# A change to a kernel

A Trainium2 kernel in raw Bass. Each change is traced through the code before it is run; then its result is given, and at the end why.

## The inputs

From the reference program:

~~~python
D_MODEL = 1024
BATCH = 1
SEQ = 256
DEPTH = 2
CHUNK = 64
Q_BLOCK = 128
CONV_DIM = D_MODEL // 2
CONV_WIDTH = 3
HG_HEADS = 4
HG_DK = 128
HG_DV = (D_MODEL // 2) // HG_HEADS
HG_FDIM = HG_HEADS * HG_DK
HG_WIDTH = HG_HEADS * HG_DV
SB_HEADS = 16
SB_HEAD_DIM = D_MODEL // SB_HEADS
SB_WIDTH = SB_HEADS * SB_HEAD_DIM
D_FF = 4 * D_MODEL
N_EVEN = (DEPTH + 1) // 2
N_ODD = DEPTH // 2
AB_IN = 3 * CONV_DIM + 2 * HG_FDIM + 2 * HG_WIDTH
AB_MIX = CONV_DIM + HG_WIDTH
AB_SPLITS = [CONV_DIM, 2 * CONV_DIM, 3 * CONV_DIM,
             3 * CONV_DIM + HG_FDIM, 3 * CONV_DIM + 2 * HG_FDIM,
             3 * CONV_DIM + 2 * HG_FDIM + HG_WIDTH]
EPS = 1e-6
SSM_GROUP = 16
N_GROUPS = D_MODEL // SSM_GROUP
SSM_STATE = 64
N_HEADS = 16
HEAD_DIM = D_MODEL // N_HEADS
ATTN_DIM = N_HEADS * HEAD_DIM
D_FF_2 = 4 * D_MODEL
N_A_LAYERS = DEPTH // 2
N_B_LAYERS = DEPTH - N_A_LAYERS
RMS_EPS = 1e-6
DT_MIN = 1e-3
DT_MAX = 1e-1
_drawn_inputs = setup_inputs
def setup_inputs(seed=0):
    out = dict(first_inputs(seed))
    for name, value in second_inputs(seed + 1).items():
        if name != "x":
            out[name + "_2"] = value
    return out
def setup_inputs(seed=0):
    import zlib
    import numpy as np
    out = dict(_drawn_inputs(seed))
    spreads = {}
    factors = {'norm_mix': 4.422,
     'norm_mlp': 20.273,
     'hg_norm': 64.0,
     'lb_logits': 6.332,
     'q_norm': 200.0,
     'k_norm': 200.0,
     'mix_norm_2': 60.011,
     'ssm_log_dt_2': 27.096,
     'ssm_a_re_2': 64.0,
     'ssm_a_im_2': 24.896,
     'ssm_b_re_2': 36.504,
     'ssm_b_im_2': 34.632,
     'ssm_c_re_2': 35.336,
     'ssm_c_im_2': 35.848,
     'kv_norm_2': 57.532,
     'mlp_norm_2': 31.239,
     'w_qkv': 5.119,
     'w_out_c': 5.06,
     'b_f_2': 7.678}
    for name, (base, spread) in spreads.items():
        noise = np.random.default_rng([zlib.crc32(name.encode()), seed]).standard_normal(out[name].shape)
        drawn = base * np.exp(spread * noise) if base else spread * noise
        out[name] = __import__('jax').numpy.asarray(drawn.astype(out[name].dtype))
    for name, factor in factors.items():
        out[name] = (out[name] * factor).astype(out[name].dtype)
    return out
~~~

## The kernel

This version passes the check below. Parts that the changes do not touch are left out, as marked.

~~~python
from contextlib import ExitStack
import numpy as np
import concourse.bass as bass
from concourse import mybir
F32 = mybir.dt.float32
F32R = mybir.dt.float32r
I32 = mybir.dt.int32
ALU = mybir.AluOpType
ACT = mybir.ActivationFunctionType
AX = mybir.AxisListType
P = 128
D = 1024
S = 256
KT = D // P
FF = 4 * D
CW = 2 * P
NB = S // P
EPS = 1e-6
UNITS = 6 * D // P
START_GROUPS = 4
ADA_COLS = 7 * 512 + P
MLP_CHUNKS = FF // CW
HG_HEADS = 4
HEADS = 16
HD = D // HEADS
ARENA = 24576
# ... lines 27 to 37 left out
PARAM_COLS = [("c", KT), ("ada_b", 2 * UNITS), ("norm_mix", 2 * KT), ("norm_mlp", 2 * KT), ("lb", 12),
              ("hg_norm", 4), ("conv_w", 12), ("q_norm", 1), ("k_norm", 1), ("mix_norm_2", 2 * KT),
              ("mlp_norm_2", 2 * KT), ("kv_norm_2", KT), ("final_norm_2", KT), ("ssm_d", KT), ("b_f", 1)]
Q_IN, Q_V0, Q_OUT0, Q_MLP0 = 0, 12, 14, 18
Q_QK, Q_V1, Q_OUT1, Q_MLP1 = 50, 58, 62, 66
# ... lines 43 to 48 stand in the diff
        self.sem = ctx.enter_context(nc.semaphore(name))
        self.name, self.table, self.n = name, table, 0
    def mark(self, *key):
        self.n += 1
        self.table[(self.name,) + key] = self.n
        return self.sem, 1
    def at(self, *key):
        return self.sem, self.table.get((self.name,) + key, 1)
    def last(self):
        return self.sem, self.n
# ... lines 59 to 64 left out
def write(nc, p, out, table):
    ctx = ExitStack()
    with ctx:
        pe, vec, act, pool, sp = nc.tensor, nc.vector, nc.scalar, nc.gpsimd, nc.sync
        def sb(name, shape, dt=F32):
            return ctx.enter_context(nc.sbuf_tensor(name, shape, dt))
# ... lines 71 to 79 left out
        stage = [sb(f"w_stage{s}", [P, 2048]) for s in range(2)]
        whi = [sb(f"w_hi{s}", [P, 2048], F32R) for s in range(2)]
        wlo = [sb(f"w_lo{s}", [P, 2048], F32R) for s in range(2)]
        ada = sb("ada_stage", [P, 4, KT * P])
        ada_rows = sb("ada_rows", [P, 4, P])
        cpad = sb("c_padded", [P, KT, 32])
        mod = sb("mod", [P, 2 * UNITS])
        ident = sb("ident", [P, P])
# ... lines 88 to 93 stand in the diff
        jt = sb("rotate", [P, P])
        rstd = sb("rstd", [P, S])
        gain = sb("gain", [P, KT])
        small = sb("small", [P, 64])
        arena = sb("arena", [P, ARENA])
# ... lines 99 to 104 left out
        PS = ctx.enter_context(nc.psum_tensor("PS", [P, 4096], F32))
        act_y = act_a
        par = {}
# ... lines 108 to 111 left out
        def bank(b, n=512):
            return PS[:, b * 512:b * 512 + n]
# ... lines 114 to 122 left out
        par_here, par2_here, x_here = sem("params_here"), sem("params2_here"), sem("x_here")
# ... lines 124 to 126 left out
        pool_step = signal("gpsimd_step")
        w_lo = signal("w_lo_ready")
        vec_mod = signal("modulation_ready")
        vec_norm = signal("vector_norm_step")
        vec_out = signal("vector_evacuated")
        vec_mlp = signal("vector_mlp_step")
        vec_mix = signal("vector_mixer_step")
# ... lines 134 to 136 left out
        act_out = signal("scalar_evacuated")
        act_mlp = signal("scalar_mlp_step")
        act_mix = signal("scalar_mixer_step")
        w_used = signal("w_used")
        ada_read = signal("ada_stage_read")
# ... lines 142 to 144 left out
        pe_mix = signal("tensor_mixer_step")
        sgn, nsgn = small[:, 40:41], small[:, 41:42]
        u0, vt0 = carve(24 * S, NB * 512)
        u0 = u0.rearrange("p (m t) -> p m t", m=24)
        vt0 = vt0.rearrange("p (b n) -> p b n", b=NB)
# ... lines 150 to 155 left out
        vt2 = vt2.rearrange("p (b n) -> p b n", b=NB)
        squares0 = arena[:, 0:KT * S].rearrange("p (k t) -> p k t", k=KT)
        masks = [arena[:, ARENA - 1024 + n * P:ARENA - 1024 + (n + 1) * P] for n in range(8)]
        adaf = ada[:].rearrange("p s n -> p (s n)")
        squares_ssm = adaf[:, 2048:4096].rearrange("p (k t) -> p k t", k=KT)
# ... lines 161 to 166 stand in the diff
            pool.memset(eps[:], EPS)
            pool.memset(one[:], 1.0)
            pool.memset(halfpi[:], float(np.pi / 2)).then_inc(*pool_step.mark())
            pool.wait_ge(*pool_step.last())
            pool.affine_select(out=ident[:], in_=ident[:], compare_op=ALU.not_equal, fill=1.0, base=0,
# ... lines 172 to 174 left out
            pool.wait_ge(*pool_step.last())
            pool.affine_select(out=jt[:], in_=jt[:], compare_op=ALU.not_equal, fill=1.0, base=64,
                               pattern=[[-1, P]], channel_multiplier=1).then_inc(*pool_step.mark())
            pool.wait_ge(*pool_step.last())
            pool.memset(blk[0:64, 0:64], 1.0 / HD).then_inc(*pool_step.mark())
            pool.wait_ge(*pool_step.last())
            pool.memset(blk[64:128, 64:128], 1.0 / HD).then_inc(*consts.mark())
            pool.wait_ge(*consts.last())
# ... lines 183 to 202 left out
            pool.tensor_copy(masks[7], ident[:]).then_inc(*pool_step.mark("masks"))
# ... lines 204 to 211 left out
        def sync_group(g):
            for kh in range(2):
# ... lines 214 to 221 left out
                sp.dma_start(t.rearrange("p (a n) -> p a n", a=4), src).then_inc(here, 16)
        def pe_group(g, row_bank=7):
            if g >= START_GROUPS + 1:
                pe.wait_ge(*ada_row.at(g - 1))
            for kh in range(2):
                t, here, n = ada_slot(g, kh)
                t = t.rearrange("p (a k n) -> p a k n", a=4, k=4)
                pe.wait_ge(here, 16 * n)
                for k in range(4):
                    for a in range(4):
                        m = pe.matmul(PS[32 * a:32 * a + 32, row_bank * 512:row_bank * 512 + P],
                                      cpad[:, 4 * kh + k, :], t[:, a, k, :], start=kh == 0 and k == 0,
                                      stop=kh == 1 and k == 3, skip_group_check=True, tile_position=(0, 32 * a))
                m.then_inc(*ada_read.mark(2 * (g - START_GROUPS) + kh))
        def act_rows(g, row_bank=7):
            act.wait_ge(*ada_read.at(2 * (g - START_GROUPS) + 1))
# ... lines 238 to 250 stand in the diff
            vec.scalar_tensor_tensor(gain[:], scale_cols, 1.0, g, ALU.add, ALU.mult).then_inc(
                *vec_norm.mark(j, "gain"))
            vec.wait_ge(*vec_norm.last())
        def act_prep(q):
            s = q % 2
            act.wait_ge(w_here[s], 16 * (q // 2 + 1))
            if q >= 2:
                act.wait_ge(*w_used.at(q - 2))
            for h in range(2):
                c = slice(h * 1024, (h + 1) * 1024)
                act.activation(whi[s][:, c], stage[s][:, c], ACT.Copy).then_inc(*w_hi.mark(q, h))
        def vec_prep(q):
            s = q % 2
            for h in range(2):
                c = slice(h * 1024, (h + 1) * 1024)
                vec.wait_ge(*w_hi.at(q, h))
                vec.tensor_tensor(wlo[s][:, c], stage[s][:, c], whi[s][:, c].bitcast(F32),
                                  ALU.subtract).then_inc(*w_lo.mark(q, h))
        def pe_up(q, o_of, token_major=False, wide=False, lo_of=None, norm=None, free=False):
            s = q % 2
            wh = whi[s][:].rearrange("p (k n) -> p k n", k=KT)
            wl = wlo[s][:].rearrange("p (k n) -> p k n", k=KT)
            h_hi, h_lo = (hh_wide, hl_wide) if wide else (hh, hl)
            pe.wait_ge(*w_lo.at(q, 0))
            for t in range(2):
                o, c = o_of(t), slice(t * P, (t + 1) * P)
                for k in range(KT):
                    if t == 0 and k == KT // 2:
                        pe.wait_ge(*w_lo.at(q, 1))
                    if t == 0 and lo_of is not None:
                        pe.wait_ge(*lo_of(k))
                    for n, (w, a) in enumerate(((wh, h_hi), (wh, h_lo), (wl, h_hi))):
                        first, last = k == 0 and n == 0, k == KT - 1 and n == 2
                        if token_major:
                            m = pe.matmul(o, a[:, k, c], w[:, k, :], start=first, stop=last)
                        else:
                            m = pe.matmul(o, w[:, k, c], a[:, k, :], start=first, stop=last)
                    if t == 1 and free and k < KT - 1:
                        m.then_inc(*h_free.mark(q, k))
                if t == 1:
                    m.then_inc(*w_used.mark(q))
                if norm is not None:
                    (pe_strips, pe_sum)[t](norm)
        def half_bank(q):
            return lambda t: PS[:, q % 2 * 512 + t * S:q % 2 * 512 + (t + 1) * S]
        def pe_gemm(q0, n, evacuated, token_major=False, lo_of=None, norm=None, after=None, free=False):
            for i in range(n):
                q = q0 + i
                if i >= 2:
                    pe.wait_ge(*evacuated(q - 2))
                pe_up(q, half_bank(q), token_major, lo_of=lo_of if i == 0 else None,
                      norm=norm if i == 0 else None, free=free and i == n - 1)
                if after is not None and i in after:
                    after[i]()
        def act_copies(q0, n, dst, token_major=False, scale=None, before_last=None):
            for i in range(n):
                q = q0 + i
                act_prep(q + 1)
                if i == n - 1 and before_last is not None:
                    before_last()
                act.wait_ge(*w_used.at(q))
                if scale is not None:
                    for b in range(NB):
                        m = act.activation(dst[:, b, i * CW:(i + 1) * CW], bank(q % 2)[:, b * S:(b + 1) * S],
                                           ACT.Copy, scale=scale[:, b:b + 1])
                else:
                    o = dst[:, :, i * CW:(i + 1) * CW] if token_major else dst[:, 2 * i:2 * i + 2, :]
                    m = act.activation(o, bank(q % 2).rearrange("p (a t) -> p a t", a=2), ACT.Copy)
                m.then_inc(*act_out.mark(q))
        def vec_scaled(q0, n, dst, scale=None, before=None, after=None):
# ... lines 321 to 360 left out
        def added(j, q0):
            return lambda q: vec_norm.at(j, "x", 2 * (q - q0) + 1)
        def preps(prep, q0, n):
            for q in range(q0, q0 + n):
                prep(q + 1)
# ... lines 366 to 448 left out
        def pe_mlp(l, j, groups=None, between=None):
# ... lines 450 to 461 left out
            def down(q, c):
# ... lines 463 to 465 left out
                pe.wait_ge(*vec_mlp.at(l, c, "lo"))
                for kk in range(2):
                    pe.wait_ge(*w_lo.at(q, kk))
                    a_h, a_l = ah[:, kk * S:(kk + 1) * S], al[:, kk * S:(kk + 1) * S]
                    for n in range(KT):
                        cc = slice(n * P, (n + 1) * P)
                        for i, (w, a) in enumerate(((wh, a_h), (wh, a_l), (wl, a_h))):
                            m = pe.matmul(PS[:, n * S:(n + 1) * S], w[:, kk, cc], a,
                                          start=c == 0 and kk == 0 and n % 2 == 0 and i == 0, stop=False,
                                          skip_group_check=True)
                m.then_inc(*w_used.mark(q))
            if l < 2:
                pe.wait_ge(*vec_norm.at(j, "shift lo"))
            up(q0, 0)
            for c in range(MLP_CHUNKS):
# ... lines 481 to 491 stand in the diff
            q0 = MLP_AT[l]
            def square(c):
                act.wait_ge(*vec_mlp.at(l, c, "evacuated"))
                if l < 2:
# ... lines 496 to 499 left out
                    act.wait_ge(*act_mlp.last())
                act.activation(act_a[:], act_a[:], ACT.Square).then_inc(*act_mlp.mark(l, c, "squared"))
            def split(c, q_before):
                act.wait_ge(*w_used.at(q_before))
                act.wait_ge(*act_mlp.at(l, c, "squared"))
                act.activation(ah[:], act_a[:], ACT.Copy).then_inc(*act_mlp.mark(l, c, "hi"))
# ... lines 506 to 509 left out
            for c in range(MLP_CHUNKS - 1):
                q = q0 + 2 * c + 1
                split(c, q - 1)
# ... lines 513 to 520 stand in the diff
            split(MLP_CHUNKS - 1, q - 1)
            if q + 1 < TOTAL:
                act_prep(q + 1)
        def vec_mlp_program(l, j, between=None):
            q0 = MLP_AT[l]
            a2 = act_a[:].rearrange("p (a t) -> p a t", a=2)
            def evacuate(q, c):
                vec.wait_ge(*w_used.at(q))
                if c:
                    vec.wait_ge(*vec_mlp.at(l, c - 1, "lo"))
# ... lines 531 to 537 left out
            def split(c):
                vec.wait_ge(*act_mlp.at(l, c, "hi"))
                vec.tensor_tensor(al[:], act_a[:], ah[:].bitcast(F32), ALU.subtract).then_inc(
# ... lines 541 to 556 left out
        def vec_mlp_end(l, j, gate, g=None):
            vec.wait_ge(*w_used.at(MLP_AT[l] + 2 * MLP_CHUNKS - 1))
            for n in range(KT + 2):
                if n < KT:
                    vec.scalar_tensor_tensor(x[:, n, :], PS[:, n * S:(n + 1) * S],
                                             gate[:, n:n + 1] if gate is not None else one[:],
                                             x[:, n, :], ALU.mult, ALU.add).then_inc(*vec_norm.mark(j, "x", n))
                if n >= 2 and g is not None:
                    vec_tile_lo(j, n - 2, g)
        def act_mlp_end(j, g):
            for k in range(KT):
# ... lines 568 to 575 stand in the diff
        sc0h = sc0.rearrange("p (h t) -> p h t", h=HG_HEADS)
        sc1h = sc1[:, 0:512].rearrange("p (h t) -> p h t", h=HG_HEADS)
        hqf = u0[:, 12:16, :].rearrange("p h t -> p (h t)")
        hg_ex = small[:, 28:40]
# ... lines 580 to 651 stand in the diff
            lb, oml, tmp, ex = small[:, 16:20], small[:, 20:24], small[:, 24:28], hg_ex
            vec.tensor_tensor(tmp, lg[:, 0:4], lg[:, 4:8], ALU.max).then_inc(*vec_mix.mark())
# ... lines 654 to 661 stand in the diff
            settle()
            vec.tensor_tensor(tmp, tmp, ex[:, 8:12], ALU.add).then_inc(*vec_mix.mark())
            settle()
            vec.reciprocal(tmp, tmp).then_inc(*vec_mix.mark())
# ... lines 666 to 679 stand in the diff
                for b, dst in ((0, sc0h[:, :, 0:P]), (1, sc1h)):
# ... lines 681 to 688 stand in the diff
                def seg(t):
                    return t.rearrange("p (n a c) -> p n a c", a=2, c=c)
                left_total = seg(pre)[:, :, 0, c - 1:c].to_broadcast([P, n, c])
                right_total = seg(pre)[:, :, 1, c - 1:c].to_broadcast([P, n, c])
                settle()
                if lev >= 2:
                    vec.wait_ge(*pe_mix.at("hgrn scores", lev - 2))
                vec.tensor_tensor(seg(q_)[:, :, 1, :], seg(hqf)[:, :, 1, :], seg(pre)[:, :, 1, :],
# ... lines 697 to 745 stand in the diff
                                  ALU.subtract).then_inc(*vec_mix.mark("hgrn lo", m))
        def qkv_bank(i, t):
# ... lines 748 to 754 stand in the diff
                if i >= 2:
                    pe.wait_ge(*act_out.at(q - 2))
                width = S + 2 if i < 8 else S
# ... lines 758 to 768 stand in the diff
                if i == 0:
                    act_part(2)
                    act_root(2)
                if i == 7:
                    for k in range(KT):
                        act.wait_ge(*vec_norm.at(2, "normed", k))
                        act_wait_free(q, k)
                        act.activation(hh[:, k, :], xn[:, k, :], ACT.Identity, bias=shift[:, k:k + 1]).then_inc(
                            *act_norm.mark(2, "hi in full", k))
                if i < 8:
                    act.wait_ge(*vec_out.at(q))
                    for t in range(2):
                        o = qk1[:, 2 * i + t, :]
                        m = act.activation(o, o, ACT.Identity, bias=shift_out(i)[:, t:t + 1])
                else:
# ... lines 784 to 791 stand in the diff
                vec_prep(q + 1)
                if i == 0:
                    vec_rstd(2)
                if i == 7:
                    for k in range(KT):
                        vec.wait_ge(*act_norm.at(2, "hi in full", k))
                        vec.scalar_tensor_tensor(hl[:, k, :], xn[:, k, :], shift[:, k:k + 1],
                                                 hh[:, k, :].bitcast(F32), ALU.add, ALU.subtract).then_inc(
                            *vec_norm.mark(2, "lo in full", k))
                if i < 8:
                    vec.wait_ge(*w_used.at(q))
# ... lines 803 to 810 left out
        def pe_attend_out(name, h, w_s0, w_s1, vt):
# ... lines 812 to 814 left out
            pe.matmul(o[:, P:S], vt[:, 1, h * HD:(h + 1) * HD], w_s1, start=False, stop=True,
                      skip_group_check=True).then_inc(*pe_mix.mark(name, "out", h))
# ... lines 817 to 844 left out
        def pe_stick(side):
# ... lines 846 to 1265 left out
            def settle():
                vec.wait_ge(*vec_mix.last())
# ... lines 1268 to 1391 left out
            def settle():
                vec.wait_ge(*vec_mix.last())
# ... lines 1394 to 1519 left out
        def act_first_modulated():
            act.wait_ge(*vec_norm.at(0, "gain"))
            for t in range(KT):
                act.activation(hh[:, t, :], xa[:, t, :], ACT.Identity, bias=mod[:, t:t + 1],
                               scale=gain[:, t:t + 1]).then_inc(*act_norm.mark(0, "hi", t))
# ... lines 1525 to 1535 left out
        def vec_first_modulated():
            for t in range(KT):
                vec.tensor_scalar(squares0[:, t, :], xa[:, t, :], gain[:, t:t + 1], mod[:, t:t + 1],
                                  ALU.mult, ALU.add).then_inc(*vec_norm.mark(0, "modulated", t))
            for t in range(KT):
                vec.wait_ge(*vec_norm.at(0, "modulated", t))
                vec.wait_ge(*act_norm.at(0, "hi", t))
                vec.tensor_tensor(hl[:, t, :], squares0[:, t, :], hh[:, t, :].bitcast(F32),
                                  ALU.subtract).then_inc(*vec_norm.mark(0, "lo", t // 2 * 2))
        gate1, gate2 = mod[:, 16:24], mod[:, 40:48]
        gate1b, gate2b = mod[:, UNITS + 16:UNITS + 24], mod[:, UNITS + 40:UNITS + 48]
        SHIFTS = {1: mod[:, 24:32], 2: mod[:, UNITS:UNITS + 8], 3: mod[:, UNITS + 24:UNITS + 32]}
        NORMS = {1: gain, 2: gain, 3: gain,
                 4: par["mix_norm_2"][:, 0:KT], 5: par["mlp_norm_2"][:, 0:KT],
                 6: par["kv_norm_2"], 7: par["mlp_norm_2"][:, KT:2 * KT],
                 8: par["final_norm_2"], 9: par["mix_norm_2"][:, KT:2 * KT]}
# ... lines 1552 to 1564 stand in the diff
                    sync_weights(g // 2)
            for q in range(2, TOTAL):
                sync_weights(q)
                for g in groups.get(q, ()):
# ... lines 1569 to 1574 stand in the diff
            pool_states_to_outputs()
            pool_ssm_toeplitz()
            pool_gates()
            pool_fox()
        def scalar_program():
            act.dma_start(ptile[:, KT:], p["params"][:, KT:]).then_inc(par2_here, 16)
            act.dma_start(x[:], p["x"]).then_inc(x_here, 16)
            act.wait_ge(par_here, 16)
            act.activation(small[:, 8:16], par["c"], ACT.Sigmoid).then_inc(*act_mix.mark("c"))
            act.wait_ge(par2_here, 16)
# ... lines 1585 to 1607 stand in the diff
            act_mlp_program(1, 3, between=act_ssm_taps)
            act.wait_ge(*pool_step.at("toeplitz"))
# ... lines 1610 to 1633 left out
        def vector_program():
# ... lines 1635 to 1637 left out
            vec.wait_ge(par_here, 16)
            vec.wait_ge(*act_mix.at("c"))
            vec.wait_ge(*vec_mod.last())
# ... lines 1641 to 1665 stand in the diff
            vec_mlp_program(1, 3, between=vec_ssm_taps)
            vec.wait_ge(*pool_step.at("toeplitz"))
            vec_mlp_end(1, 4, gate2b)
# ... lines 1669 to 1684 left out
        def tensor_program():
            pe.wait_ge(*consts.at())
            pe_first_norm()
            pe.wait_ge(*vec_mod.at("c"))
            for g in range(START_GROUPS):
                pe_group(g, 2 + g)
# ... lines 1691 to 1703 stand in the diff
            pe_ssm()
            pe_gemm(Q_GLU, 8, vec_out.at, free=True)
            pe_mlp(2, 5)
            pe_gemm(Q_K2, 4, vec_out.at, lo_of=lo_of(6), norm=6, after={1: pe_gates})
# ... lines 1708 to 1727 left out
def cols(v):
    v = np.asarray(v)
    return v.reshape(-1, P).T
def layout(i):
# ... lines 1732 to 1750 left out
    pv = {"c": cols(g["c"]), "ada_b": cols(g["ada_b"]), "norm_mix": cols(g["norm_mix"]),
# ... lines 1752 to 1755 left out
          "ssm_d": cols(g["ssm_d_2"]), "b_f": np.tile(g["b_f_2"], P // HEADS)[:, None]}
# ... lines 1757 to 1778 left out
~~~

## The check

Each version is built for the chip and then run in the instruction-level simulator with its race detector on. The run must end, and the outputs must be finite and agree with the reference within bounds. A version can fail by a data race, a semaphore race, a deadlock, NaN or inf, wrong values, a read of memory that it has not written, or a refusal by the build. The simulator fills memory that was never written with NaN and refuses most reads of bytes that still belong to an earlier tile. The race detector takes semaphore waits and drains, with what follows from them, as order. Queue order serves between TensorE's matmuls and transposes, except in the row-tile case below; on another engine it does not order a compute instruction's write after an earlier compute instruction's read, whatever the distance. It also counts as data races, when nothing orders them, two engines on one PSUM bank and 32-partition quadrant, reads included; two matmuls from different row tiles of one tiling mode into one bank and quadrant; and two Pool instructions in which different Q7 cores both read or both write the same 16 partitions, the cores being counted from each operand's start partition. A wait on an engine's compute instruction covers its earlier compute instructions. Most reads of SBUF or PSUM bytes last written under another tensor's name are refused, padding included.

## Change 1, to the kernel above

~~~diff
--- before.py
+++ after.py
@@ -43,6 +43,7 @@
 Q_GLU, Q_MLP2 = 98, 106
 Q_K2, Q_V2, Q_Q2, Q_OUT2, Q_MLP3 = 138, 142, 146, 150, 154
 TOTAL = 186
+FIRST = (8, 9, 6, 7, 12, 13, 2, 3, 4, 5, 0, 1, 10, 11)
 MLP_AT = (Q_MLP0, Q_MLP1, Q_MLP2, Q_MLP3)
 class Signal:
     def __init__(self, nc, ctx, table, name):
@@ -88,6 +89,7 @@
         ones = sb("ones", [P, P])
         ones_h = sb("ones_h", [P, P])
         blk = sb("ones_blk", [P, P])
+        eps16 = sb("eps_16th", [P, 1])
         eps = sb("eps", [P, 1])
         one = sb("one", [P, 1])
         halfpi = sb("halfpi", [P, 1])
@@ -161,6 +163,7 @@
         def pool_constants():
             pool.memset(ident[:], 0.0)
             pool.memset(blk[:], 0.0)
+            pool.memset(eps16[:], EPS / 16)
             pool.memset(jt[:], 0.0)
             pool.memset(ones[:], 1.0 / D)
             pool.memset(ones_h[:], 1.0 / P)
@@ -238,13 +241,13 @@
             if g >= 4:
                 act.wait_ge(*ada_col.at(g - 4))
             act.activation(ada_rows[:, g % 4, :], bank(row_bank, P), ACT.Copy).then_inc(*ada_row.mark(g))
-        def pe_columns(g):
+        def pe_columns(g, at=ADA_COLS):
             pe.wait_ge(*ada_row.at(g))
-            pe.matmul(PS[:, ADA_COLS + 4 * g:ADA_COLS + 4 * g + 4], ada_rows[:, g % 4, :], ident[:, 0:97:32],
+            pe.matmul(PS[:, at + 4 * g:at + 4 * g + 4], ada_rows[:, g % 4, :], ident[:, 0:97:32],
                       start=True, stop=True, skip_group_check=True).then_inc(*ada_col.mark(g))
-        def vec_mod_add(a0, a1):
+        def vec_mod_add(a0, a1, at=ADA_COLS):
             vec.wait_ge(*ada_col.at(a1 // 4 - 1))
-            vec.tensor_tensor(mod[:, a0:a1], PS[:, ADA_COLS + a0:ADA_COLS + a1], par["ada_b"][:, a0:a1],
+            vec.tensor_tensor(mod[:, a0:a1], PS[:, at + a0:at + a1], par["ada_b"][:, a0:a1],
                               ALU.add).then_inc(*vec_mod.mark(a1))
             vec.wait_ge(*vec_mod.last())
         def vec_gain(j, g, scale_cols):
@@ -481,11 +484,11 @@
                 if c + 1 < MLP_CHUNKS:
                     up(q0 + 2 * c + 1, c + 1)
                 down(q0 + 2 * c + 2 if c + 1 < MLP_CHUNKS else q0 + 2 * c + 1, c)
-                if groups is not None and 1 <= c <= 12:
+                if groups is not None and 1 <= c <= 14:
                     if c % 2:
-                        pe_group(groups + (c - 1) // 2)
+                        pe_group(groups + c // 2)
                     else:
-                        pe_columns(groups + (c - 1) // 2)
+                        pe_columns(groups + c // 2 - 1)
                 if between is not None and c == 7:
                     between()
         def act_mlp_program(l, j, groups=None, between=None):
@@ -513,8 +516,8 @@
                 act_prep(q + 1)
                 square(c + 1)
                 act_prep(q + 2)
-                if groups is not None and c % 2 and c <= 11:
-                    act_rows(groups + (c - 1) // 2)
+                if groups is not None and c % 2 and c <= 13:
+                    act_rows(groups + c // 2)
                 if between is not None and c == 7:
                     between()
             q = q0 + 2 * MLP_CHUNKS - 1
@@ -568,8 +571,8 @@
                 act_tile_hi(j, k, g)
                 act_tile_square(j, k)
         HG0 = 24 * S + NB * 512
-        pre, suf, ql, kl, kk_, sc0, sc1, y_, t1, ql2, kl2, p_, cv = [
-            arena[:, HG0 + n * 1024:HG0 + (n + 1) * 1024] for n in range(13)]
+        pre, suf, ql, kl, kk_, sc0, sc1, y_, t1, ql2, kl2, p_, cv, t0 = [
+            arena[:, HG0 + n * 1024:HG0 + (n + 1) * 1024] for n in range(14)]
         a_b, a_c, a_h, hq, hf, hg = (u0[:, 4 * n:4 * n + 4, :] for n in range(6))
         def heads(t):
             return t.rearrange("p (h t) -> p h t", h=HG_HEADS)
@@ -580,72 +583,112 @@
         hg_keys = [(ql, kl), (ql2, kl2)]
         def score_bank(lev):
             return 4 if lev < 0 else 2 + 2 * (lev % 2)
-        def pe_hgrn(groups):
-            def block_scores(lev, key, query):
-                for b in range(NB):
-                    for h in range(HG_HEADS):
-                        cols = slice(h * S + b * P, h * S + (b + 1) * P)
-                        o = (score_bank(lev) + b) * 512 + h * P
-                        m = pe.matmul(PS[:, o:o + P], key[:, cols], query[:, cols], start=True, stop=True)
-                m.then_inc(*pe_mix.mark("hgrn scores", lev))
-            pe.wait_ge(*vec_mix.at("hgrn keys"))
-            block_scores(-1, kk_, hqf)
-            for lev in range(7):
-                if lev:
-                    pe_columns(groups + lev - 1)
-                pe_group(groups + lev)
-                q_, k_ = hg_keys[lev % 2]
+        def pool_hgrn():
+            for h in range(2):
+                pool.wait_ge(*ada_read.at(h - 2))
+            for t in (ql, kl, ql2, kl2, sc0):
+                pool.memset(t, 0.0)
+            pool.memset(sc1[:, 0:512], 0.0)
+            pool.memset(suf, 1.0).then_inc(*pool_step.mark("hgrn cleared"))
+        def pe_hgrn_level(lev):
+            if lev < 0:
+                pe.wait_ge(*vec_mix.at("hgrn keys"))
+                pe.wait_ge(*act_out.at(3))
+                query, key = hqf, kk_
+            else:
+                query, key = hg_keys[lev % 2]
                 if lev >= 1:
                     pe.wait_ge(*vec_mix.at("hgrn kept", lev - 2))
                 pe.wait_ge(*vec_mix.at("hgrn scaled", lev))
-                block_scores(lev, k_, q_)
-            pe_columns(groups + 6)
-            pe_group(groups + 7)
-            pe_columns(groups + 7)
-            q_, k_ = hg_keys[1]
-            pe.wait_ge(*vec_mix.at("hgrn scaled", 7))
-            for h in range(HG_HEADS):
-                m = pe.matmul(PS[:, h * P:(h + 1) * P], k_[:, h * S:h * S + P], q_[:, h * S + P:(h + 1) * S],
-                              start=True, stop=True)
-            m.then_inc(*pe_mix.mark("hgrn far"))
+            if lev == 7:
+                for h in range(HG_HEADS):
+                    m = pe.matmul(PS[:, 3072 + h * P:3072 + (h + 1) * P], key[:, h * S:h * S + P],
+                                  query[:, h * S + P:(h + 1) * S], start=True, stop=True)
+                m.then_inc(*pe_mix.mark("hgrn far"))
+                return
+            for b in range(NB):
+                for h in range(HG_HEADS):
+                    cols = slice(h * S + b * P, h * S + (b + 1) * P)
+                    o = (score_bank(lev) + b) * 512 + h * P
+                    m = pe.matmul(PS[:, o:o + P], key[:, cols], query[:, cols], start=True, stop=True)
+            m.then_inc(*pe_mix.mark("hgrn scores", lev))
+        def first_dst(i):
+            n = FIRST[i]
+            if n < 12:
+                return u0[:, 2 * n:2 * n + 2, :]
+            return vt0[:, :, (n - 12) * CW:(n - 11) * CW]
+        MIX0_LEVELS = {4 + n: n - 1 for n in range(9)}
+        MIX0_GROUPS = {2: 4, 5: 5, 8: 6, 11: 7}
+        def pe_mixer0():
+            for i in range(14):
+                if i >= 2:
+                    pe.wait_ge(*act_out.at(i - 2))
+                pe_up(i, half_bank(i), FIRST[i] >= 12,
+                      lo_of=(lambda k: vec_norm.at(0, "lo", k // 2 * 2)) if i == 0 else None)
+                if i - 1 in MIX0_GROUPS:
+                    pe_columns(MIX0_GROUPS[i - 1])
+                if i in MIX0_LEVELS:
+                    pe_hgrn_level(MIX0_LEVELS[i])
+                if i in MIX0_GROUPS:
+                    pe_group(MIX0_GROUPS[i])
+            pe_group(8)
             pe.wait_ge(*vec_mix.at("hgrn scores"))
             for h in range(HG_HEADS):
                 o_h = PS[:, 2048 + h * S:2048 + (h + 1) * S]
                 pe.matmul(o_h, vt0[:, 0, h * P:(h + 1) * P], sc0h[:, h, :], start=True, stop=False,
                           skip_group_check=True)
-                m = pe.matmul(o_h[:, P:S], vt0[:, 1, h * P:(h + 1) * P], sc1h[:, h, :], start=False, stop=True,
-                              skip_group_check=True)
-            m.then_inc(*pe_mix.mark("hgrn out"))
-            pe.wait_ge(*act_mix.at("hgrn squares"))
-            for b in range(2):
-                m = pe.matmul(bank(2 + b), ones_h[:], ql[:, b * 512:(b + 1) * 512], start=True, stop=True)
+                pe.matmul(o_h[:, P:S], vt0[:, 1, h * P:(h + 1) * P], sc1h[:, h, :], start=False, stop=True,
+                          skip_group_check=True).then_inc(*pe_mix.mark("hgrn out", h))
+            pe_columns(8)
+            for h in range(HG_HEADS):
+                pe.wait_ge(*act_mix.at("hgrn squares", h))
+                m = pe.matmul(PS[32 * h:32 * h + 32, 1024:1024 + S], ones_h[:, 0:32], heads(ql)[:, h, :],
+                              start=True, stop=True, skip_group_check=True, tile_position=(0, 32 * h))
             m.then_inc(*pe_mix.mark("hgrn sums"))
-            pe.wait_ge(*vec_mix.at("hgrn lo", 7))
-        def act_hgrn(groups):
-            act.wait_ge(*act_out.last())
-            act.activation(hf, hf, ACT.Sigmoid).then_inc(*act_mix.mark("hgrn forget"))
-            act.activation(heads(y_), hg, ACT.Sigmoid).then_inc(*act_mix.mark("hgrn gate"))
-            act.wait_ge(*vec_mix.at("hgrn logits"))
-            act.activation(hg_ex, hg_ex, ACT.Exp).then_inc(*act_mix.mark("hgrn exp"))
-            for g in range(groups, groups + 8):
-                act_rows(g)
-            act.wait_ge(*pe_mix.at("hgrn out"))
-            act.activation(ql, PS[:, 2048:3072], ACT.Square).then_inc(*act_mix.mark("hgrn squares"))
-            act.wait_ge(*pe_mix.at("hgrn sums"))
-            act.activation(kl, PS[:, 1024:2048], ACT.Sqrt, bias=eps[:]).then_inc(*act_mix.mark("hgrn root"))
+            pe_group(9)
+            pe.wait_ge(*vec_mix.at("hgrn rstd"))
+            for h in range(HG_HEADS):
+                pe.matmul(hgrn_spread(h), ones_h[32 * h:32 * h + 32, :], kl[32 * h:32 * h + 32, 0:S], start=True,
+                          stop=True, tile_position=(32 * h, 0)).then_inc(
+                    *pe_mix.mark("hgrn spread", h))
+            pe_columns(9)
+        def hgrn_spread(h):
+            return bank((2, 3, 6, 4)[h], S)
+        def act_mixer0():
+            for i in range(14):
+                act_prep(i + 1)
+                act.wait_ge(*w_used.at(i))
+                z = bank(i % 2).rearrange("p (a t) -> p a t", a=2)
+                if i == 12 or i == 13:
+                    act.activation(heads(y_)[:, 2 * i - 24:2 * i - 22, :], z, ACT.Sigmoid).then_inc(
+                        *act_mix.mark("hgrn gate", i))
+                act.activation(first_dst(i), z, ACT.Sigmoid if i < 2 else ACT.Copy).then_inc(*act_out.mark(i))
+                if i in MIX0_GROUPS:
+                    act_rows(MIX0_GROUPS[i])
+                if i == 11:
+                    cw = par["conv_w"]
+                    act.wait_ge(*vec_mix.at("conv product"))
+                    for tap, d in ((2, cv), (1, t1), (0, t0)):
+                        for m in range(4):
+                            a = act.activation(heads(d)[:, m, :], heads(p_)[:, m, :], ACT.Copy,
+                                               scale=cw[:, 4 * tap + m:4 * tap + m + 1])
+                        a.then_inc(*act_mix.mark("conv tap", tap))
+            act_rows(8)
             act.wait_ge(*vec_mix.at("conv"))
             for m in range(4):
                 act.activation(hh[:, m, :], heads(cv)[:, m, :], ACT.Copy).then_inc(*act_mix.mark("hgrn hi", m))
-            act.wait_ge(*vec_mix.at("hgrn y"))
+            for h in range(HG_HEADS):
+                act.wait_ge(*pe_mix.at("hgrn out", h | 1))
+                act.activation(heads(ql)[:, h, :], PS[:, 2048 + h * S:2048 + (h + 1) * S], ACT.Square).then_inc(
+                    *act_mix.mark("hgrn squares", h))
+            act.wait_ge(*pe_mix.at("hgrn sums"))
+            act.activation(kl[:, 0:S], PS[:, 1024:1024 + S], ACT.Sqrt, bias=eps16[:], scale=1 / 16).then_inc(
+                *act_mix.mark("hgrn root"))
+            act_rows(9)
             for m in range(4, 8):
+                act.wait_ge(*vec_mix.at("hgrn y", m))
                 act.activation(hh[:, m, :], heads(y_)[:, m - 4, :], ACT.Copy).then_inc(*act_mix.mark("hgrn hi", m))
-        def vec_hgrn():
-            vec.wait_ge(*act_out.at(Q_OUT0 - 1))
-            vec.memset(suf, 1.0)
-            for t in (ql, kl, ql2, kl2):
-                vec.memset(t, 0.0)
-            vec.memset(sc0, 0.0)
-            vec.memset(sc1[:, 0:512], 0.0)
+        def vec_hgrn_bounds():
             def settle():
                 vec.wait_ge(*vec_mix.last())
             lg = par["lb"]
@@ -654,8 +697,8 @@
             settle()
             vec.tensor_tensor(tmp, tmp, lg[:, 8:12], ALU.max).then_inc(*vec_mix.mark())
             settle()
-            for r in range(3):
-                vec.tensor_tensor(ex[:, 4 * r:4 * r + 4], lg[:, 4 * r:4 * r + 4], tmp, ALU.subtract).then_inc(
+            for q in range(3):
+                vec.tensor_tensor(ex[:, 4 * q:4 * q + 4], lg[:, 4 * q:4 * q + 4], tmp, ALU.subtract).then_inc(
                     *vec_mix.mark("hgrn logits"))
             vec.wait_ge(*act_mix.at("hgrn exp"))
             vec.tensor_tensor(tmp, ex[:, 0:4], ex[:, 4:8], ALU.add).then_inc(*vec_mix.mark())
@@ -666,14 +709,19 @@
             settle()
             vec.tensor_tensor(lb, ex[:, 0:4], tmp, ALU.mult).then_inc(*vec_mix.mark())
             settle()
-            vec.tensor_scalar(oml, lb, -1.0, 1.0, ALU.mult, ALU.add).then_inc(*vec_mix.mark())
-            vec.wait_ge(*act_mix.at("hgrn forget"))
-            settle()
-            for h in range(HG_HEADS):
-                vec.tensor_scalar(heads(pre)[:, h, :], hf[:, h, :], oml[:, h:h + 1], lb[:, h:h + 1],
-                                  ALU.mult, ALU.add).then_inc(*vec_mix.mark())
-            settle()
-            vec.tensor_scalar(kk_, pre, -1.0, 1.0, ALU.mult, ALU.add).then_inc(*vec_mix.mark("hgrn keys"))
+            vec.tensor_scalar(oml, lb, -1.0, 1.0, ALU.mult, ALU.add).then_inc(*vec_mix.mark("hgrn bounds"))
+        def vec_mixer0():
+            lb, oml = small[:, 16:20], small[:, 20:24]
+            def settle():
+                vec.wait_ge(*vec_mix.last())
+            def forget():
+                vec.wait_ge(*act_out.at(1))
+                vec.wait_ge(*vec_mix.at("hgrn bounds"))
+                for h in range(HG_HEADS):
+                    vec.tensor_scalar(heads(pre)[:, h, :], hf[:, h, :], oml[:, h:h + 1], lb[:, h:h + 1],
+                                      ALU.mult, ALU.add).then_inc(*vec_mix.mark())
+                settle()
+                vec.tensor_scalar(kk_, pre, -1.0, 1.0, ALU.mult, ALU.add).then_inc(*vec_mix.mark("hgrn keys"))
             def keep_scores(lev):
                 vec.wait_ge(*pe_mix.at("hgrn scores", lev))
                 mask = masks[lev if lev >= 0 else 7]
@@ -681,8 +729,7 @@
                     vec.copy_predicated(dst, mask.bitcast(I32).unsqueeze(1).to_broadcast([P, HG_HEADS, P]),
                                         bank(score_bank(lev) + b).rearrange("p (h t) -> p h t", h=HG_HEADS)
                                         ).then_inc(*vec_mix.mark("hgrn kept", lev))
-            vec.wait_ge(*pool_step.at("masks"))
-            for lev in range(8):
+            def level(lev):
                 c = 2 ** lev
                 q_, k_ = hg_keys[lev % 2]
                 n = HG_HEADS * S // (2 * c)
@@ -697,49 +744,69 @@
                                   ALU.mult).then_inc(*vec_mix.mark())
                 vec.tensor_tensor(seg(k_)[:, :, 0, :], seg(kk_)[:, :, 0, :], seg(suf)[:, :, 0, :],
                                   ALU.mult).then_inc(*vec_mix.mark("hgrn scaled", lev))
-                settle()
                 if lev < 7:
+                    settle()
                     vec.tensor_tensor(seg(suf)[:, :, 0, :], seg(suf)[:, :, 0, :], right_total,
                                       ALU.mult).then_inc(*vec_mix.mark())
                     settle()
                     vec.tensor_tensor(seg(pre)[:, :, 1, :], seg(pre)[:, :, 1, :], left_total,
                                       ALU.mult).then_inc(*vec_mix.mark())
-                    keep_scores(lev - 1)
-                else:
+            def conv_product():
+                vec.wait_ge(*act_out.at(9))
+                vec.tensor_tensor(heads(p_), a_c, a_h, ALU.mult).then_inc(*vec_mix.mark("conv product"))
+            def conv_sum():
+                for sh, tap, d in ((1, 1, t1), (2, 0, t0)):
+                    vec.wait_ge(*act_mix.at("conv tap", tap))
+                    settle()
+                    vec.tensor_tensor(heads(cv)[:, :, sh:S], heads(cv)[:, :, sh:S], heads(d)[:, :, 0:S - sh],
+                                      ALU.add).then_inc(*vec_mix.mark())
+                settle()
+                vec.tensor_tensor(heads(cv), heads(cv), a_b, ALU.mult).then_inc(*vec_mix.mark("conv"))
+            def gated(i):
+                two = slice(2 * i - 24, 2 * i - 22)
+                vec.wait_ge(*act_out.at(i))
+                vec.tensor_tensor(heads(y_)[:, two, :], heads(y_)[:, two, :], hg[:, two, :], ALU.mult).then_inc(
+                    *vec_mix.mark("hgrn gated", i))
+            for i in range(14):
+                vec_prep(i + 1)
+                if i == 2:
+                    forget()
+                if i == 3:
+                    vec.wait_ge(*pool_step.at("masks"))
+                    vec.wait_ge(*pool_step.at("hgrn cleared"))
+                if i == 4:
+                    vec.wait_ge(*act_out.at(3))
+                if 4 <= i <= 11:
+                    level(i - 4)
+                    keep_scores(i - 5)
+                if i == 10:
+                    conv_product()
+                if i == 12:
+                    settle()
                     keep_scores(6)
+                    vec.wait_ge(*pe_mix.at("hgrn far"))
                     settle()
-                    vec.wait_ge(*pe_mix.at("hgrn far"))
-                    vec.tensor_copy(sc0h[:, :, P:S], bank(0).rearrange("p (h t) -> p h t", h=HG_HEADS)).then_inc(
+                    vec.tensor_copy(sc0h[:, :, P:S], bank(6).rearrange("p (h t) -> p h t", h=HG_HEADS)).then_inc(
                         *vec_mix.mark("hgrn scores"))
-            cw = par["conv_w"]
-            vec.tensor_tensor(heads(p_), a_c, a_h, ALU.mult).then_inc(*vec_mix.mark())
-            settle()
-            for m in range(4):
-                vec.tensor_scalar(heads(cv)[:, m, :], heads(p_)[:, m, :], cw[:, 8 + m:9 + m], None,
-                                  ALU.mult).then_inc(*vec_mix.mark())
-            for tap, sh in ((1, 1), (0, 2)):
-                settle()
-                for m in range(4):
-                    d = heads(cv)[:, m, sh:S]
-                    vec.scalar_tensor_tensor(d, heads(p_)[:, m, 0:S - sh], cw[:, 4 * tap + m:4 * tap + m + 1], d,
-                                             ALU.mult, ALU.add).then_inc(*vec_mix.mark())
-            settle()
-            vec.tensor_tensor(heads(cv), heads(cv), a_b, ALU.mult).then_inc(*vec_mix.mark("conv"))
-            vec.wait_ge(*act_mix.at("hgrn root"))
-            vec.reciprocal(kl, kl).then_inc(*vec_mix.mark())
+                    conv_sum()
+            gated(12)
+            gated(13)
             for m in range(4):
                 vec.wait_ge(*act_mix.at("hgrn hi", m))
                 vec.tensor_tensor(hl[:, m, :], heads(cv)[:, m, :], hh[:, m, :].bitcast(F32),
                                   ALU.subtract).then_inc(*vec_mix.mark("hgrn lo", m))
-            vec.wait_ge(*act_mix.at("hgrn gate"))
-            vec.tensor_tensor(heads(y_), heads(y_), hg, ALU.mult).then_inc(*vec_mix.mark())
-            settle()
+            vec.wait_ge(*vec_mix.at("hgrn gated", 13))
             for h in range(HG_HEADS):
-                vec.scalar_tensor_tensor(heads(t1)[:, h, :], PS[:, 2048 + h * S:2048 + (h + 1) * S],
-                                         par["hg_norm"][:, h:h + 1], heads(kl)[:, h, :],
-                                         ALU.mult, ALU.mult).then_inc(*vec_mix.mark())
-            settle()
-            vec.tensor_tensor(y_, y_, t1, ALU.mult).then_inc(*vec_mix.mark("hgrn y"))
+                vec.wait_ge(*act_mix.at("hgrn squares", h | 1))
+                vec.scalar_tensor_tensor(heads(y_)[:, h, :], PS[:, 2048 + h * S:2048 + (h + 1) * S],
+                                         par["hg_norm"][:, h:h + 1], heads(y_)[:, h, :],
+                                         ALU.mult, ALU.mult).then_inc(*vec_mix.mark("hgrn weighted", h))
+            vec.wait_ge(*act_mix.at("hgrn root"))
+            vec.reciprocal(kl[:, 0:S], kl[:, 0:S]).then_inc(*vec_mix.mark("hgrn rstd"))
+            for h in range(HG_HEADS):
+                vec.wait_ge(*pe_mix.at("hgrn spread", h))
+                vec.tensor_tensor(heads(y_)[:, h, :], heads(y_)[:, h, :], hgrn_spread(h), ALU.mult).then_inc(
+                    *vec_mix.mark("hgrn y", 4 + h))
             for m in range(4, 8):
                 vec.wait_ge(*act_mix.at("hgrn hi", m))
                 vec.tensor_tensor(hl[:, m, :], heads(y_)[:, m - 4, :], hh[:, m, :].bitcast(F32),
@@ -748,7 +815,7 @@
             return (2 * (i % 2) + t) * 512
         def qkv_view(i):
             return PS[:, i % 2 * 1024:(i % 2 + 1) * 1024].rearrange("p (a n) -> p a n", a=2)[:, :, 0:S]
-        def pe_qkv(groups):
+        def pe_qkv():
             pe.wait_ge(*vec_norm.at(2, "shift lo"))
             for i in range(12):
                 q = Q_QK + i
@@ -758,11 +825,7 @@
                 pe_up(q, lambda t: PS[:, qkv_bank(i, t):qkv_bank(i, t) + width], i >= 8, i < 8,
                       {0: lo_of(2), 8: lambda k: vec_norm.at(2, "lo in full", k)}.get(i), 2 if i == 0 else None,
                       i == 7)
-                if i % 2:
-                    pe_columns(groups + i // 2)
-                else:
-                    pe_group(groups + i // 2)
-        def act_qkv(groups, shift):
+        def act_qkv(shift):
             for i in range(12):
                 q = Q_QK + i
                 act_prep(q + 1)
@@ -784,8 +847,6 @@
                     act.wait_ge(*w_used.at(q))
                     m = act.activation(vt1[:, :, (i - 8) * CW:(i - 7) * CW], qkv_view(i), ACT.Copy)
                 m.then_inc(*act_out.mark(q))
-                if i % 2 == 0:
-                    act_rows(groups + i // 2)
         def vec_qkv(g, shift):
             for i in range(12):
                 q = Q_QK + i
@@ -1552,13 +1613,14 @@
         def sync_weights(q):
             if q >= 2:
                 sp.wait_ge(*w_lo.at(q - 2, 1))
-            sp.dma_start(stage[q % 2][:], p["w"][q:q + 1, :, :].rearrange("a p n -> (a p) n")).then_inc(
+            at = FIRST[q] if q < 14 else q
+            sp.dma_start(stage[q % 2][:], p["w"][at:at + 1, :, :].rearrange("a p n -> (a p) n")).then_inc(
                 w_here[q % 2], 16)
         def sync_program():
             sp.dma_start(par["c"], p["params"][:, 0:KT]).then_inc(par_here, 16)
-            groups = {Q_OUT0 + 1: list(range(4, 12))}
-            groups |= {Q_MLP0 + 3 + 4 * n: [12 + n] for n in range(6)}
-            groups |= {Q_QK + 2 * n: [18 + n] for n in range(6)}
+            groups = {2: [4], 4: [5], 7: [6], 10: [7], 13: [8], 14: [9]}
+            groups |= {Q_MLP0 + 2 + 4 * n: [10 + n] for n in range(7)}
+            groups |= {Q_OUT1: [17], Q_OUT1 + 1: list(range(18, 24))}
             for g in range(START_GROUPS):
                 sync_group(g)
                 if g % 2:
@@ -1569,6 +1631,7 @@
                     sync_group(g)
         def gpsimd_program():
             pool_constants()
+            pool_hgrn()
             pool_masks()
             pool_stick()
             pool_inputs_to_states()
@@ -1585,23 +1648,24 @@
             act.wait_ge(x_here, 16)
             act.wait_ge(*consts.at())
             act_first_norm()
+            act.wait_ge(*vec_mix.at("hgrn logits"))
+            act.activation(hg_ex, hg_ex, ACT.Exp).then_inc(*act_mix.mark("hgrn exp"))
             for g in range(START_GROUPS):
                 act_rows(g, 2 + g)
                 if g % 2 == 0 and g:
                     act_prep(0)
             act_first_modulated()
-            act_copies(Q_IN, 12, u0)
-            act_copies(Q_V0, 2, vt0, token_major=True)
-            act_hgrn(4)
+            act_mixer0()
             act.wait_ge(*vec_norm.at(1, "gain"))
             act_shift_hi(1, SHIFTS[1])
             act_residual(Q_OUT0, 1, NORMS[1])
-            act_mlp_program(0, 1, groups=12)
+            act_mlp_program(0, 1, groups=10)
             act.wait_ge(*vec_norm.at(2, "gain"))
             act_shift_hi(2, SHIFTS[2])
             act_mlp_end(2, NORMS[2])
-            act_qkv(18, SHIFTS[2])
-            act_stick({12: act_ssm_load, 13: act_ssm_steps, 17: act_ssm_rotations})
+            act_qkv(SHIFTS[2])
+            side = {2 * n: (lambda n=n: act_rows(17 + n, 4)) for n in range(7)}
+            act_stick(side | {14: act_ssm_load, 16: act_ssm_steps, 18: act_ssm_rotations})
             act.wait_ge(*vec_norm.at(3, "gain"))
             act_shift_hi(3, SHIFTS[3])
             act_residual(Q_OUT1, 3, NORMS[3])
@@ -1641,25 +1705,24 @@
             vec.tensor_tensor(cpad[:, :, 0], small[:, 8:16], par["c"], ALU.mult).then_inc(*vec_mod.mark("c"))
             vec.wait_ge(x_here, 16)
             vec_first_norm()
+            vec.wait_ge(par2_here, 16)
+            vec_hgrn_bounds()
             vec_prep(0)
-            vec.wait_ge(par2_here, 16)
             vec_mod_add(0, 16)
             vec_gain(0, par["norm_mix"][:, 0:KT], mod[:, 8:16])
             vec_first_modulated()
-            preps(vec_prep, Q_IN, 14)
-            vec_hgrn()
-            vec_mod_add(16, 48)
+            vec_mixer0()
+            vec_mod_add(16, 40)
             vec_gain(1, par["norm_mlp"][:, 0:KT], mod[:, 32:40])
             vec_shift_lo(1, SHIFTS[1])
             vec_residual(Q_OUT0, 1, gate1, NORMS[1])
             vec_mlp_program(0, 1)
-            vec_mod_add(48, 72)
+            vec_mod_add(40, 68)
             vec_gain(2, par["norm_mix"][:, KT:2 * KT], mod[:, UNITS + 8:UNITS + 16])
             vec_shift_lo(2, SHIFTS[2])
             vec_mlp_end(0, 2, gate2, NORMS[2])
             vec_qkv(NORMS[2], SHIFTS[2])
-            vec_mod_add(72, 96)
-            vec_stick({15: vec_ssm_angles})
+            vec_stick({13: lambda: vec_mod_add(68, 96, 5 * 512), 17: vec_ssm_angles})
             vec_gain(3, par["norm_mlp"][:, KT:2 * KT], mod[:, UNITS + 32:UNITS + 40])
             vec_shift_lo(3, SHIFTS[3])
             vec_residual(Q_OUT1, 3, gate1b, NORMS[3])
@@ -1691,13 +1754,12 @@
                 if g:
                     pe_columns(g - 1)
             pe_columns(START_GROUPS - 1)
-            pe_gemm(Q_IN, 12, act_out.at, lo_of=lambda k: vec_norm.at(0, "lo", k // 2 * 2))
-            pe_gemm(Q_V0, 2, act_out.at, token_major=True)
-            pe_hgrn(4)
-            pe_gemm(Q_OUT0, 4, added(1, Q_OUT0), free=True)
-            pe_mlp(0, 1, groups=12)
-            pe_qkv(18)
-            pe_stick({})
+            pe_mixer0()
+            pe_gemm(Q_OUT0, 4, added(1, Q_OUT0), lo_of=lambda k: vec_mix.at("hgrn lo", k), free=True)
+            pe_mlp(0, 1, groups=10)
+            pe_qkv()
+            pe_stick({2 * n + t: (lambda n=n, t=t: pe_columns(17 + n, 5 * 512) if t else pe_group(17 + n, 4))
+                      for n in range(7) for t in range(2)})
             pe_gemm(Q_OUT1, 4, added(3, Q_OUT1), free=True)
             pe_mlp(1, 3, between=pe_ssm_taps)
             pe_full(4)
~~~

### Trace

1. Hunks in order.
- `FIRST`: order of the 14 input weight blocks.
- `eps16` [P,1], memset on Pool.
- `pe_columns` and `vec_mod_add`: column base `at`.
- First MLP: groups 10 to 16, c up to 14.
- `t0`: a fourteenth arena block.
- HGRN rewrite: `pool_hgrn` clears; levels run between projections; far scores in bank 6; sums and spread use tile positions; conv taps on ScalarE; bounds computed early.
- `pe_qkv`/`act_qkv`: groups removed.
- `sync_weights` reads `FIRST[q]`; the group schedule changes.
- Stick: groups 17 to 23, rows in bank 4, columns in bank 5. SSM side work moves to 14, 16, 18 and 17.

2. Arena. HG0 = 24·256 + 2·512 = 7168. Fourteen blocks end at 21504; masks start at 24576 − 1024 = 23552. No overlap. `squares0` is words 0..2047, the `a_b`/`a_c` part of `u0`. It is first overwritten at i=6, after PE waited on every "lo". Closed.

3. Does the permutation match destinations? i=0,1 give n=8,9, `u0` tiles 16..19, which is `hf` with Sigmoid. i=2,3 give 12..15, `hq`. i=4,5 give n=12,13, `vt0`, and `FIRST[i] >= 12` makes them token-major. i=6,7 are `a_c`, 8,9 `a_h`, 10,11 `a_b`, 12,13 `hg`. The gate writes heads `2*i-24`: 0..1, then 2..3. The vector waits are act_out 1, 3, 9, "conv tap" (after act_out 11) and 12/13. Each matches.

4. Pool clears. `pool.wait_ge(*ada_read.at(h - 2))` uses keys −2 and −1, marked by group 3 (2·(3−4)+kh), so start-group reads are over. VectorE waits on "hgrn cleared" at i=3 before its first write to `ql`, `kl` or `sc0` at i=4. Where `xa` and the start slots lie is left out, so nothing is concluded about `xa` against the clears.

5. Score banks, from `MIX0_LEVELS`: i=4 gives −1, i=5 gives 0, i=12 gives 7. Level −1 writes banks 4,5; level 0 banks 2,3; level 1 banks 4,5 after kept −1; level 6 banks 2,3 after kept 4. Level 7 uses bank 6. Reused banks are ordered by "kept". `hg_keys` reuse waits on "hgrn scores", lev−2.

6. Is a level kept twice? At i=11 `keep_scores(i - 5)` is `keep_scores(6)`, and i=12 calls it again. The first needs PE level 6, issued after up(11), whose "scaled 6" came at vector i=10; no cycle. `settle()` separates the two writes, and the same values go under the same mask. PE rewrites bank 2 only after "hgrn scores", marked later. Redundant but harmless. "kept 6" has no waiter in the PE code.

7. Cycles between engines. Group 4: DMA after weight 2, PE after up(2), ACT row at i=2; `act_prep(3)` came first, so PE's up(3) can be fed. Group 5: PE at i=5 after level 0, needing vector i=4, which needs act_out(3) and `act_prep(5)`. Group 6 at i=8 needs scaled 3 (vector i=7). Group 7 at i=11 needs scaled 6 (vector i=10). ACT at i=11 then waits for the conv product, issued at vector i=10 after kept 5; PE level 5 follows up(10). Vector i=11 needs `act_prep(12)`, issued at the top of ACT i=11. Sync at 13 waits at most for group 7 to be read, and weight 13 is already issued. Group 9 stands after weight 14, and group 8's reads follow up(13). No cycle.

8. Bank 7. PE writes no bank 7 between `pe_group(g)` and `pe_columns(g)`, and `pe_columns` waits for `ada_row(g)`, so the ACT read is alone. `vec_mod_add(16, 40)` waits for column group 9; the next printed PE bank 7 write is group 10 in the MLP, behind the residual.

9. Output. Each head's first matmul starts all 256 columns, then accumulates P:S; head 1's start comes after head 0 is complete. ACT waits on "hgrn out", h|1, so bank 4 is finished while PE writes bank 5. Vector waits on squares h|1, so ACT has left that bank. `ql` is overwritten after PE finished level 6, through "hgrn out".

10. Sums: K=128, M=32, outputs at partitions 32h with tile (0,32h), all in bank 2; different column tiles and quadrants, allowed by the Trainium skill's PSUM page. Spread: K=32 at row 32h, M=128, into banks 2, 3, 6, 4. Do different row tiles share a bank? `(2, 3, 6, 4)[h]` gives each its own. PE waits for "hgrn rstd", which follows ACT's root read of bank 2 and vector's reads of bank 4. Bank 6's copy is done, bank 3's keep too.

11. Arithmetic: sqrt(m/16 + EPS/16) = sqrt(m+EPS)/4, reciprocal 4·rstd; 32 rows times 1/128 times 4 gives rstd. Correct. `y_` in place: weighted precedes rstd, and the spread wait returns through rstd, so that write is covered. Each operation has one PSUM input.

12. Convolution: tap 2 into `cv`, tap 1 into `t1` shifted 1, tap 0 into `t0` shifted 2; columns 4·tap+m equal the old ones. Waits on tap 1 and tap 0 cover `cv`. `settle()` stands between adds.

13. Next GEMM. `lo_of` waits "hgrn lo" k. lo 0 follows `gated(13)`, so act_out(13) is done and banks 0,1 are free. hh is rewritten after w_used(13), and hl after the matching hi. Closed.

14. Bounds. `par2_here` is waited first. ACT's Exp waits "hgrn logits", placed after first norm on both engines, before ACT's rows; vector waits only for Exp. `forget` waits "hgrn bounds".

15. Modulation columns. Groups 4..9 give up to 40; 10..16 give 40..67; 17..23 give 68..95. `gate2` (40:48), shift 2 (48:56) and scale (56:64) are ready at `vec_mod_add(40, 68)`. `gate1b` is 64:72, used after both adds. In the MLP, c=1 gives group 10, c=7 group 13, c=13 group 16; columns at c=2..14. Sync places group 10+n after weight Q_MLP0+2+4n, waiting only for earlier uses.

16. Stick. PE side 2n issues the group, 2n+1 the columns; ACT side 2n copies rows; vector side 13 reads bank 5, columns 68..95, after group 23. Sync issues weights 62 and 63 before groups 18..23, so qkv preparation does not depend on them. SSM load at 14 comes after ACT's last row copy at 12. The stick body, its PSUM banks and whether it calls side 18 are left out; only key 17 was reached before. No fault follows from printed lines.

17. Weighing. No certain fault was found. The riskiest new accesses are the row-tiled spreads, closed by `bank((2, 3, 6, 4)[h], S)` and the "hgrn rstd" wait, and the Pool clears, closed against staging by `ada_read`. Unseen stick banks and `xa` placement leave some doubt. The forecast is a pass.

Verdict before the run: it passes the check (chance of passing: 77 in 100).

### Result

The version passed the check. It also gave the right result on a Trainium2 chip.

## Why change 1 passed

A near version failed with a data race:

~~~text
RaceCondition: Single-core race (core 0)
READ(arena) without proper synchronization with prior op WRITE(arena) which is Activation instruction #34, but this READ is only synchronized with Activation instructions through #33.
Prior Instruction I-884 : ACT Activation wait:S[w_used]>=4 out=[dt.float32@arena_set+3584:[[24576, 128], [1, 512]]] in=[dt.float32@PS_set+512:[[4096, 128], [1, 512]], 0, 1, 0] func=ActivationFunctionType.Copy  update:S[scalar_evacuated]++1
[cut]
~~~

From that version to this one (the hunks that bear on the fault; 11 others are left out):

~~~diff
--- before.py
+++ after.py
@@ -598,4 +594,5 @@
             if lev < 0:
                 pe.wait_ge(*vec_mix.at("hgrn keys"))
+                pe.wait_ge(*act_out.at(3))
                 query, key = hqf, kk_
             else:
~~~

The easiest place to break is level −1, now run inside the projections. `hqf` is `u0` tiles 12..15, which ScalarE fills at i=2 (`FIRST` 6) and i=3 (`FIRST` 7). TensorE reads it at i=4. There `pe_up(4)` has waited only for `act_out.at(2)`. Its `w_lo` wait leads back to `act_prep(4)`, which ScalarE issues just before the copy of i=3. "hgrn keys" needs only `act_out.at(1)`. None of these covers that copy, so `pe.wait_ge(*act_out.at(3))` must.

The near version lacked that line. Its message names a prior write at arena+3584 = 14·256, 512 wide, from PS+512 with `w_used`>=4: the copy of i=3. Being synchronized only through Activation #33, one short of #34, fits a wait that ends at `act_prep(4)`. The reader is cut; the added wait stands before TensorE's matmul on `hqf`. In the printed code VectorE first reads `hqf` at i=4, behind `vec_prep(5)`, whose `w_hi` wait already reaches past that copy.

In the kernel before the change, `vec_hgrn` opened with `vec.wait_ge(*act_out.at(Q_OUT0 - 1))`, so "hgrn keys" covered every projection copy. The rule comes from the message and the check: a read of what another engine wrote needs a wait that reaches the writing instruction itself.

The trace in hindsight. The forecast was right, but the deciding wait was never tested. Step 3 checked `act_out` 3 only among "The vector waits", and steps 5 to 7 traced banks and cycles without asking who wrote `hqf` before TensorE's read. Step 17 named the spreads and the Pool clears as riskiest.

Step 16 is false in "only key 17 was reached before": the earlier ScalarE side keys were 12, 13 and 17, and VectorE's was 15.

Step 16 leaned on the left-out stick body, and step 4 left the unseen place of `xa` open. The pass, in simulation and on the chip, settles both doubts for this version.

To carry over. When a stage is moved from after a set of projections into their loop, check for each engine that reads a projection's output that some wait reaches the last copy into that operand; for TensorE reading the copy of the trip before, a bank-reuse wait two trips back and a weight-preparation wait stop short of it.
